# A change to a kernel

A Trainium2 kernel in Tile. Each change is traced through the code before it is run; then its result is given, and at the end why.

## The inputs

From the reference program:

~~~python
D_MODEL = 1024
BATCH = 1
SEQ = 1024
DEPTH = 1
MIX_WIDTH = D_MODEL
FOX_WIDTH = MIX_WIDTH // 2
FOX_HEAD_DIM = 64
FOX_HEADS = FOX_WIDTH // FOX_HEAD_DIM
GLA_WIDTH = MIX_WIDTH - FOX_WIDTH
GLA_HEADS = 4
GLA_VAL_DIM = GLA_WIDTH // GLA_HEADS
GLA_KEY_DIM = GLA_VAL_DIM // 2
GLA_KEY_WIDTH = GLA_HEADS * GLA_KEY_DIM
GLA_GATE_RANK = 16
GLA_GATE_TEMP = 16.0
GLA_CHUNK = 64
Q_BLOCK = 128
D_FF = ((8 * D_MODEL // 3 + 255) // 256) * 256
LN_EPS = 1e-5
RMS_EPS = 1e-6
N_MOD = 6
DEEPNORM_ALPHA = (2.0 * DEPTH) ** 0.25
DEEPNORM_BETA = (8.0 * DEPTH) ** -0.25
IN_SPLITS = [
    FOX_WIDTH,
    FOX_WIDTH,
    FOX_WIDTH,
    FOX_HEADS,
    GLA_KEY_WIDTH,
    GLA_KEY_WIDTH,
    GLA_WIDTH,
    GLA_GATE_RANK,
    GLA_WIDTH,
]
IN_WIDTH = sum(IN_SPLITS)
kernel_name = "hymba_fox_gla_deepnorm_adaln_layer"
_drawn_inputs = setup_inputs
def setup_inputs(seed: int = 0) -> dict:
    key = jax.random.key(seed)
    ks = jax.random.split(key, 17)
    f32 = jnp.float32
    nrm = lambda k, shape, s: (jax.random.normal(k, shape, f32) * s)
    return {
        "x": nrm(ks[0], (BATCH, SEQ, D_MODEL), 1.0),
        "c": nrm(ks[1], (BATCH, D_MODEL), 1.0),
        "w_c": nrm(ks[2], (D_MODEL, N_MOD * D_MODEL), 0.3 * D_MODEL ** -0.5),
        "b_c": nrm(ks[3], (N_MOD * D_MODEL,), 0.02),
        "w_in": nrm(ks[4], (D_MODEL, IN_WIDTH), D_MODEL ** -0.5),
        "b_f": nrm(ks[5], (FOX_HEADS,), 0.1),
        "w_a2": nrm(ks[6], (GLA_GATE_RANK, GLA_KEY_WIDTH), GLA_GATE_RANK ** -0.5),
        "b_a": nrm(ks[7], (GLA_KEY_WIDTH,), 0.1),
        "g_gla": 1.0 + nrm(ks[8], (GLA_WIDTH,), 0.02),
        "w_o": nrm(ks[9], (MIX_WIDTH, D_MODEL), DEEPNORM_BETA * MIX_WIDTH ** -0.5),
        "ln1_g": 1.0 + nrm(ks[10], (D_MODEL,), 0.02),
        "ln1_b": nrm(ks[11], (D_MODEL,), 0.02),
        "w_gate": nrm(ks[12], (D_MODEL, D_FF), D_MODEL ** -0.5),
        "w_up": nrm(ks[13], (D_MODEL, D_FF), D_MODEL ** -0.5),
        "w_down": nrm(ks[14], (D_FF, D_MODEL), DEEPNORM_BETA * D_FF ** -0.5),
        "ln2_g": 1.0 + nrm(ks[15], (D_MODEL,), 0.02),
        "ln2_b": nrm(ks[16], (D_MODEL,), 0.02),
    }
def setup_inputs(seed=0):
    import zlib
    import numpy as np
    out = dict(_drawn_inputs(seed))
    spreads = {}
    factors = {'b_f': 27.486,
     'b_a': 4.432,
     'g_gla': 21.652,
     'ln1_g': 2.77,
     'ln1_b': 2.673,
     'ln2_g': 23.059,
     'ln2_b': 23.18}
    for name, (base, spread) in spreads.items():
        noise = np.random.default_rng([zlib.crc32(name.encode()), seed]).standard_normal(out[name].shape)
        drawn = base * np.exp(spread * noise) if base else spread * noise
        out[name] = jnp.asarray(drawn.astype(out[name].dtype))
    for name, factor in factors.items():
        out[name] = (out[name] * factor).astype(out[name].dtype)
    return out
~~~

## The kernel

This version passes the check below. Parts that the changes do not touch are left out, as marked.

~~~python
from contextlib import ExitStack, nullcontext
import concourse.bass as bass
import concourse.tile as tile
from concourse import bass_utils, mybir
from concourse.masks import make_identity
from concourse._compat import with_exitstack
F32 = mybir.dt.float32
F32R = mybir.dt.float32r
U8 = mybir.dt.uint8
I32 = mybir.dt.int32
AF = mybir.ActivationFunctionType
ALU = mybir.AluOpType
P = 128
D = 1024
S = 1024
NK = D // P
NT = S // P
FOX_H = 8
GLA_H = 4
GATE_TEMP = 16.0
D_FF = 2816
NF = D_FF // P
LN_EPS = 1e-5
RMS_EPS = 1e-6
ALPHA = 2.0 ** 0.25
C_FQ, C_FK, C_FV, C_FF = 0, 512, 1024, 1536
C_GQ, C_GK, C_GV, C_GA, C_GR = 1544, 1800, 2056, 2568, 2584
# ... lines 28 to 49 left out
):
# ... lines 51 to 53 left out
    cp = ctx.enter_context(tc.tile_pool(name="consts", bufs=1))
    wp = ctx.enter_context(tc.tile_pool(name="weights", bufs=3))
    sp = ctx.enter_context(tc.tile_pool(name="slots", bufs=1))
    mp = ctx.enter_context(tc.tile_pool(name="small", bufs=2))
    psum1 = ExitStack()
    pp = psum1.enter_context(tc.tile_pool(name="psum_a", bufs=1, space=bass.MemoryType.PSUM))
    dp = ctx.enter_context(tc.tile_pool(name="scratch", bufs=1, space=bass.MemoryType.DRAM))
    uid = [0]
    def nm(s):
        uid[0] += 1
        return f"{s}_{uid[0]}"
    def slot(i, shape=(1024,), dt=F32, name="t"):
        return sp.tile([P, *shape], dt, tag=f"s{i}", name=nm(name))
    def bank(tag, name="ps"):
        return pp.tile([P, 512], F32, tag=tag, name=nm(name))
    def wide(tag, name="pw"):
        return pp.tile([P, 1024], F32, tag=tag, name=nm(name))
    def wtile(kind, shape, dt):
        return wp.tile([P, *shape], dt, tag=kind, name=nm(kind))
    def split(dst_hi, dst_lo, src):
        nc.scalar.copy(dst_hi, src)
        return nc.vector.tensor_tensor(dst_lo, src, dst_hi.bitcast(F32), op=ALU.subtract).ins
    def load_split(shape, src):
        raw = wtile("raw", shape, F32)
        nc.sync.dma_start(raw, src)
        hi = wtile("hi", shape, F32R)
        lo = wtile("lo", shape, F32R)
        split(hi, lo, raw)
        return hi, lo
    def mm3(ps, lh, ll, rh, rl, start, stop):
        nc.tensor.matmul(ps, lh, rh, start=start, stop=False)
        nc.tensor.matmul(ps, lh, rl, start=False, stop=False)
        nc.tensor.matmul(ps, ll, rh, start=False, stop=stop)
    ident = cp.tile([P, P], F32, name="ident")
    make_identity(nc, ident)
    ones = cp.tile([P, 1], F32, name="ones")
    nc.vector.memset(ones, 1.0)
    ones_r = cp.tile([P, 1], F32R, name="ones_r")
    nc.vector.tensor_copy(ones_r, ones)
    half_neg = cp.tile([P, 4], F32, name="half_neg")
# ... lines 94 to 99 left out
    cols = cp.tile([P, 56], F32, name="cols")
# ... lines 101 to 104 left out
    vcol = cp.tile([P, 24], F32, name="vcol")
    mcol = cp.tile([P, 6, 8], F32, name="mcol")
    cmask_f = mp.tile([P, P], F32, tag="mh", name="cmask_f", bufs=1)
# ... lines 108 to 111 left out
    cmask = cp.tile([P, P], U8, name="cmask")
# ... lines 113 to 116 left out
    CHUNKS = ((0, 1), (1, 1), (2, 2), (4, 2), (6, 2))
# ... lines 118 to 121 left out
        ts_ = []
# ... lines 123 to 130 left out
    def load_x(ci):
        j0, nj = CHUNKS[ci]
        w = nj * P
        tper = 8 // nj
        ts_ = []
        for g in range(nj):
            t = slot(28 + 2 * (ci % 2) + g, (tper, w), name="xb")
            nc.sync.dma_start(
                t, xr[g * tper * P : (g + 1) * tper * P, j0 * P : j0 * P + w].rearrange("(t p) n -> p t n", p=P)
            )
            ts_.append(t)
        return ts_
    def load_w(j):
        raw = wtile("raw", (384,), F32)
        nc.sync.dma_start(raw, w_in[j * P : (j + 1) * P, C_GQ : C_GQ + 384])
        return raw
    last = {}
    def after(key):
        return tc.issue_after(last[key]) if key in last else nullcontext()
# ... lines 150 to 156 left out
            wh = wtile("hi", (384,), F32R)
            wl = wtile("lo", (384,), F32R)
# ... lines 159 to 161 left out
        acc = slot((37, 32)[ci % 2], (2, w), name="macc")
# ... lines 163 to 212 left out
        for j, wh, wl, hi, lo in res:
# ... lines 214 to 258 left out
    def pbank(n=4):
        pb[0] += 1
        return bank(f"b{pfirst[0] + pb[0] % n}", "acc")
    def load_feat(col):
        return load_split((NK, P), w_in[:, col : col + P].rearrange("(k p) n -> p k n", p=P))
    def proj_half(w, dst, h, scale, nb):
        hs = slice(h * 512, (h + 1) * 512)
        ps = pbank(nb)
        for k in range(NK):
            mm3(ps, w[0][:, k, :], w[1][:, k, :], uh[k][:, hs], ul[k][:, hs], k == 0, k == NK - 1)
        if scale == 1.0:
            nc.scalar.copy(dst[:, hs], ps)
        else:
            nc.scalar.mul(dst[:, hs], ps, scale)
    def proj_feat(col, dst, scale, nb):
        w = load_feat(col)
        for h in range(2):
            proj_half(w, dst, h, scale, nb)
# ... lines 277 to 295 left out
    grow_d = dp.tile([4, D], F32, name="grow_d")
    def mod_rest(m):
        acc = slot(28 + m % 2, name="wacc")
# ... lines 299 to 310 left out
        hi = slot(37, dt=F32R, name="ah")
        lo = slot(35, dt=F32R, name="al")
# ... lines 313 to 325 left out
    def mod_cols():
        rows = wtile("raw", (P,), F32)[0:16]
        nc.sync.dma_start(rows, grow_d[1:3, :].rearrange("m (k p) -> (m k) p", p=P))
        ps = bank("b7", "mcs")
        nc.tensor.transpose(ps[:, 0:16], rows, ident[0:16, 0:16])
        nc.vector.tensor_tensor(mcol[:, 2, :], ps[:, 0:8], cols[:, 24:32], op=ALU.add)
        nc.vector.scalar_tensor_tensor(mcol[:, 3, :], ps[:, 8:16], 1.0, cols[:, 32:40], op0=ALU.add, op1=ALU.add)
        nc.vector.tensor_tensor(mcol[:, 4, :], vcol[:, 16:24], mcol[:, 3, :], op=ALU.mult)
        nc.vector.tensor_tensor(mcol[:, 4, :], mcol[:, 2, :], mcol[:, 4, :], op=ALU.add)
        nc.vector.tensor_tensor(mcol[:, 5, :], mcol[:, 3, :], vcol[:, 8:16], op=ALU.mult)
# ... lines 336 to 338 left out
    ga_tok = cp.tile([P, NT, 16], F32, tag="tok", name="ga_tok")
    def gv_t(t):
        return gv[t // 2][:, t % 2, :]
    def evac_gv0(t, ps):
        nc.scalar.copy(gv_t(t)[:, 0:264], ps[:, 0:264])
    def evac_gv1(t, ps):
        nc.scalar.copy(gv_t(t)[:, 264:512], ps[:, 0:248])
        nc.scalar.copy(ga_tok[:, t, :], ps[:, 248:264])
# ... lines 347 to 353 left out
    def gr_t(t):
        return gr[t // 2][:, t % 2, :]
    def evac_gr(h):
        def f(t, ps):
            nc.scalar.activation(gr_t(t)[:, h * 256 : (h + 1) * 256], ps[:, 0:256], AF.Silu)
            if h == 1:
                nc.gpsimd.tensor_tensor(gr_t(t), gr_t(t), ggb, op=ALU.mult)
        return f
# ... lines 362 to 365 left out
    def log_sigmoid(pss, bias, t0, t1, t2, n=P):
        for h in range(2):
            hs = slice(h * 512, (h + 1) * 512)
            nc.vector.tensor_scalar(t0[0:n, hs], pss[h][0:n, :], bias, 0.0, op0=ALU.add, op1=ALU.min)
            nc.scalar.activation(t1[0:n, hs], pss[h][0:n, :], AF.Abs, bias=bias, scale=1.0)
        nc.scalar.activation(t1[0:n], t1[0:n], AF.Exp, scale=-1.0)
        nc.vector.tensor_scalar(t2[0:n], t1[0:n], 1.0, None, op0=ALU.add)
        nc.vector.scalar_tensor_tensor(t1[0:n], t2[0:n], 1.0, t1[0:n], op0=ALU.subtract, op1=ALU.subtract)
        nc.scalar.activation(t2[0:n], t2[0:n], AF.Ln)
        nc.vector.tensor_tensor(t0[0:n], t0[0:n], t2[0:n], op=ALU.subtract)
        nc.vector.tensor_tensor(t0[0:n], t0[0:n], t1[0:n], op=ALU.add)
    wa2 = slot(36, (256,), dt=F32R, name="wa2")[0:80]
    m1 = cp.tile([P, 512], F32, tag="m1", name="m1")
    nc.gpsimd.memset(wa2.bitcast(F32), 0.0)
    wa2f = wtile("raw", (256,), F32)[0:16]
# ... lines 381 to 384 left out
    rmask = cp.tile([P, S], F32, tag="c4b", name="rmask")
    nc.gpsimd.memset(rmask, 1.0)
    nc.gpsimd.memset(rmask.rearrange("p (n t) -> p n t", t=64)[:, :, 0:1], 0.0)
    gbuf = cp.tile([P, 1024], F32, tag="c4a", name="gbuf")
# ... lines 389 to 391 left out
    ssq = cp.tile([P, 2, NT, 2], F32, name="ssq")
    rms = cp.tile([P, 2, NT, 2], F32, name="rms")
    dec = cp.tile([P, 2, 16], F32, name="dec")
    dec12 = cp.tile([P, 2, 8], F32, name="dec12")
    gaT = cp.tile([80, S], F32R, tag="c4c", name="gaT")
# ... lines 397 to 401 left out
        hs = slice(h * 512, (h + 1) * 512)
# ... lines 403 to 405 left out
    def ch(t, i):
        return t.rearrange("p (n c t) -> p n c t", c=2, t=64)[:, :, i, :]
    gtmp = []
    for p in range(2):
        gtmp.append([slot(i, name="gt") for i in ((30, 31, 33), (28, 29, 32))[p]])
# ... lines 411 to 420 left out
        bl = t1.rearrange("p (n t) -> p n t", t=64)[:, :, 63:64]
# ... lines 422 to 445 left out
    def gla_pair(p, n):
# ... lines 447 to 468 left out
        if n < NT - 1:
            kt = bank("b6", "kt")
            nc.tensor.transpose(kt[:, 0:P], gk[p][:, ns], ident)
            kts = mp.tile([P, P], F32, tag="kts", name=nm("kts"))
# ... lines 473 to 481 left out
        sq = mp.tile([P, P], F32, tag="mh", name=nm("sq"), bufs=1)
# ... lines 483 to 494 left out
    FQ_SLOT = {0: (34, 35), 1: (36, 37), 2: (28, 29), 3: (30, 31)}
# ... lines 496 to 503 left out
                def f(w=w, col=col, dst=dst, scale=scale, h=h):
                    if not w:
                        w.append(load_feat(col))
                    proj_half(w[0], dst, h, scale, 2)
# ... lines 508 to 520 left out
    pp = ctx.enter_context(tc.tile_pool(name="psum_b", bufs=1, space=bass.MemoryType.PSUM))
    pfirst[0] = 2
    fv = [slot(16 + i, (2, 512), name="fv") for i in range(4)]
    ff_tok = cp.tile([P, NT, 8], F32, tag="tok", name="ff_tok")
    def fv_t(t):
        return fv[t // 2][:, t % 2, :]
    def evac_fv0(t, ps):
        nc.scalar.copy(fv_t(t)[:, 0:264], ps[:, 0:264])
    def evac_fv1(t, ps):
        nc.scalar.copy(fv_t(t)[:, 264:512], ps[:, 0:248])
        nc.scalar.copy(ff_tok[:, t, :], ps[:, 248:256])
    proj_tok(C_FV, 264, 2, evac_fv0)
    proj_tok(C_FV + 264, 256, 2, evac_fv1)
    bf = cp.tile([8, 1], F32, name="bf")
# ... lines 535 to 537 left out
        ps = bank(f"b{h}", "fps")
# ... lines 539 to 541 left out
    f0, f1, f2 = slot(30, name="f0"), slot(31, name="f1"), cp.tile([P, S], F32, tag="c4b", name="f2")
# ... lines 543 to 546 left out
    nd = cp.tile([40, S], F32R, tag="c4a", name="nd")
    nc.scalar.copy(nd[0:8], f1[0:8])
    nc.vector.tensor_tensor(nd[32:40], f1[0:8], nd[0:8].bitcast(F32), op=ALU.subtract)
    smask = cp.tile([P, S], F32, tag="c4b", name="smask")
# ... lines 551 to 556 left out
    def gla_transposed(h):
        if not ogh:
            for i in range(4):
                ogh.append(slot(2 * i, dt=F32R, name="ogh"))
                ogl.append(slot(2 * i + 1, dt=F32R, name="ogl"))
        hs = slice(h * 512, (h + 1) * 512)
        for k in range(4):
            ps = bank(f"b{k % 2}", "ogt")
            for t in range(4):
                nc.tensor.transpose(ps[:, t * P : (t + 1) * P], gr_t(4 * h + t)[:, k * P : (k + 1) * P], ident)
            split(ogh[k][:, hs], ogl[k][:, hs], ps)
    rp_d = dp.tile([S, D], F32, name="rp_d")
    gm = wtile("raw", (D,), F32)
    nc.sync.dma_start(gm, grow_d[0, :].partition_broadcast(P))
    xbuf = cp.tile([P, 2, 512], F32, tag="c4c", name="xbuf")
    xlast = cp.tile([P, 512], F32, tag="m1", name="xlast")
    wo_g = {}
    xt, yt = [], []
    def wo_load(r0, h, slots=None):
        raw = wtile("raw", (2, 512), F32)
        hs = slice(h * 512, (h + 1) * 512)
        nc.sync.dma_start(raw, w_o[r0 : r0 + 256, hs].rearrange("(k p) n -> p k n", p=P))
        for k in range(2):
            nc.gpsimd.tensor_tensor(raw[:, k, :], raw[:, k, :], gm[:, hs], op=ALU.mult)
        if slots is None:
            hi, lo = wtile("hi", (2, 512), F32R), wtile("lo", (2, 512), F32R)
        else:
            hi, lo = [slot(i, (2, 512), dt=F32R, name="wo") for i in slots]
        split(hi, lo, raw)
        return hi, lo
    def x_load(n):
        if n < 2 * NT:
            h, t = divmod(n, NT)
            b = xbuf[:, n % 3, :] if n % 3 < 2 else xlast
            nc.sync.dma_start(b, xr[t * P : (t + 1) * P, h * 512 : (h + 1) * 512])
            xt.append(b)
    def x_store():
        if yt:
            h, t, b = yt.pop()
            nc.sync.dma_start(rp_d[t * P : (t + 1) * P, h * 512 : (h + 1) * 512], b)
    def woproj_gla(h, t):
        if h not in wo_g:
            wo_g[h] = [wo_load(512 + g * 256, h) for g in range(2)]
        n = h * NT + t
        if n == 0:
            x_load(0)
            x_load(1)
        ts = slice(t * P, (t + 1) * P)
        ps = bank("b3", "yg")
        for k in range(4):
            wh, wl = wo_g[h][k // 2]
            ins = nc.tensor.matmul(ps, ogh[k][:, ts], wh[:, k % 2, :], start=k == 0, stop=False)
            if k == 0:
                last["yg"] = ins.ins
            nc.tensor.matmul(ps, ogh[k][:, ts], wl[:, k % 2, :], start=False, stop=False)
            ins = nc.tensor.matmul(ps, ogl[k][:, ts], wh[:, k % 2, :], start=False, stop=k == 3)
        with after("yg"):
            x_store()
        b = xt[n]
        nc.vector.scalar_tensor_tensor(b, b, ALPHA, ps, op0=ALU.mult, op1=ALU.add)
        yt.append((h, t, b))
        with tc.issue_after(ins.ins):
            x_load(n + 2)
    stk = {}
    def new_stack(par, slots):
        a1, b1, a2, b2 = [slot(i, dt=F32R, name="stk") for i in slots]
        z = 64 - 64 * par
        nc.gpsimd.memset(a2[z : z + 64].bitcast(F32), 0.0)
        nc.gpsimd.memset(b2[z : z + 64].bitcast(F32), 0.0)
        nc.gpsimd.memset(a2[z : z + 2].bitcast(F32), 1.0)
        nc.gpsimd.memset(b2[z : z + 4].bitcast(F32), -1.0)
        stk[par] = (a1, a2, b1, b2)
    def fox_stack(h):
        par = h % 2
        fq, fk = fqk[h // 2]
        a1, a2, b1, b2 = stk[par]
        r = slice(64 * par, 64 * par + 64)
        o = slice(64 - 64 * par, 128 - 64 * par)
        z = 64 - 64 * par
        nc.gpsimd.tensor_scalar(a1[r], fq[r], 1.0, 1.0, op0=ALU.mult, op1=ALU.mult)
        nc.gpsimd.tensor_scalar(b1[r], fk[r], 1.0, 1.0, op0=ALU.mult, op1=ALU.mult)
        nc.vector.tensor_tensor(a1[o], fq[r], a1[r].bitcast(F32), op=ALU.subtract)
        nc.vector.tensor_tensor(b2[r], fk[r], b1[r].bitcast(F32), op=ALU.subtract)
        nc.sync.dma_start(a2[r].bitcast(F32), a1[r].bitcast(F32))
        nc.sync.dma_start(b1[o].bitcast(F32), b1[r].bitcast(F32))
# ... lines 642 to 644 left out
    PSLOT = (10, 11, 12, 13, 14, 15, 34, 35)
    OS = ((26, 27), (36, 37), (28, 29), (30, 31))
    pcount = [0]
    tcount = [0]
    def fox_scores(hp, i):
        n = (2 * i + 2) * P
        ps_ = []
        for j in range(2):
            for par in range(2):
                a1, a2, b1, b2 = stk[par]
                qb = 2 * i + j
                qs = slice(qb * P, (qb + 1) * P)
                nk = (qb + 1) * P
                sc = wide(f"w{par}", "sc")
                for c0 in range(0, n, 512):
                    cs = slice(c0, min(c0 + 512, n))
                    nc.tensor.matmul(sc[:, cs], a1[:, qs], b1[:, cs], start=True, stop=False)
                    lastsc[(hp, i)] = nc.tensor.matmul(sc[:, cs], a2[:, qs], b2[:, cs], start=False, stop=True)
                t = slot(PSLOT[pcount[0] % len(PSLOT)], name="pr")
                pcount[0] += 1
                sm = mp.tile([P, 4], F32, tag="sm", name=nm("sm"), bufs=8)
                nc.vector.tensor_tensor_reduce(
                    t[:, 0:nk], sc[:, 0:nk], smask[:, S - nk : S], op0=ALU.add, op1=ALU.min,
                    scale=-1.0, scalar=3e38, accum_out=sm[:, 0:1],
                )
# ... lines 670 to 679 left out
    def fox_values(hp, i, ps_):
        pv = bank("b2", "pv")
        for kk in range(i + 1):
            pt = slot(24 + tcount[0] % 2, (2, 512), name="pt")
            tcount[0] += 1
            for par in range(2):
                tr = bank(f"b{par}", "tr")
                for a in range(2):
                    for j in range(2):
                        nc.tensor.transpose(
                            tr[:, a * 256 + j * P : a * 256 + (j + 1) * P],
                            ps_[2 * j + par][:, (2 * kk + a) * P : (2 * kk + a + 1) * P],
                            ident,
                        )
                nc.scalar.copy(pt[:, par, :], tr)
            for a in range(2):
                kb = 2 * kk + a
                for par in range(2):
                    h = 2 * hp + par
                    nc.tensor.matmul(
                        pv[64 * par : 64 * par + 64, 0:256],
                        fv_t(kb)[:, 64 * h : 64 * h + 64],
                        pt[:, par, a * 256 : (a + 1) * 256],
                        start=kb == 0,
                        stop=kb == 2 * i + 1,
                    )
        qs = slice(i * 256, (i + 1) * 256)
        split(ofh[hp][:, qs], ofl[hp][:, qs], pv[:, 0:256])
    ofh, ofl = [], []
    new_stack(0, (20, 21, 22, 23))
# ... lines 710 to 717 left out
    def tmp512(name):
        tc2[0] += 1
        return cp.tile([P, 512], F32, tag=("c4a", "c4b")[tc2[0] % 2], name=nm(name))
    def bcast(i, v, name):
        t = slot(i, name=name)
        nc.sync.dma_start(t, v.partition_broadcast(P))
        return t
    def ln_stats(r, half, bs):
        nc.vector.bn_stats(bs[:, half, :], r[:, half * 512 : (half + 1) * 512])
    def ln_scale(bs):
        mv = mp.tile([P, 4], F32, tag="mv", name=nm("mv"), bufs=4)
        nc.vector.bn_aggr(mv[:, 0:2], bs)
        nc.vector.tensor_scalar(mv[:, 1:2], mv[:, 1:2], LN_EPS, None, op0=ALU.add)
        nc.gpsimd.tensor_tensor(mv[:, 2:3], mv[:, 1:2], half_neg[:, 0:1], op=ALU.pow)
        return mv
    def new_bs(n=2):
        return mp.tile([P, n, 6], F32, tag="bs", name=nm("bs"), bufs=4)
    z_d = dp.tile([S, D], F32, name="z_d")
    XS = ((0, 1, 2, 3), (20, 21, 22, 23))
    def mixer_loads(half):
        rt = []
        for q in range(4):
            t = 4 * half + q
            r = slot(XS[half][q], name="r")
            nc.sync.dma_start(r, rp_d[t * P : (t + 1) * P, :])
            rt.append(r)
        return rt
    def mixer_weights(half, h):
        return [
            wo_load(g * 256, h, (10 + 2 * g, 11 + 2 * g) if (half, h) == (1, 1) else None) for g in range(2)
        ]
    UNIT_BANKS = {1: ("b3",), 2: ("b3", "w0", "w1"), 3: ("b2", "b3")}
    ybank = [0]
    def mixer_units(half, rt):
        bs = [new_bs() for q in range(4)]
        wf = {}
        def unit(h, q, nb):
            hs = slice(h * 512, (h + 1) * 512)
            if h not in wf:
                wf[h] = mixer_weights(half, h)
            ts = slice((4 * half + q) * P, (4 * half + q + 1) * P)
            r = rt[q]
            ybank[0] += 1
            tag = UNIT_BANKS[nb][ybank[0] % len(UNIT_BANKS[nb])]
            ps = wide(tag, "yo")[:, 0:512] if tag[0] == "w" else bank(tag, "yo")
            for k in range(4):
                wh, wl = wf[h][k // 2]
                nc.tensor.matmul(ps, ofh[k][:, ts], wh[:, k % 2, :], start=k == 0, stop=False)
                nc.tensor.matmul(ps, ofh[k][:, ts], wl[:, k % 2, :], start=False, stop=False)
                last["yo"] = nc.tensor.matmul(ps, ofl[k][:, ts], wh[:, k % 2, :], start=False, stop=k == 3).ins
            nc.vector.tensor_tensor(r[:, hs], r[:, hs], ps, op=ALU.add)
            ln_stats(r, h, bs[q])
            if h == 1:
                mv = ln_scale(bs[q])
                nc.vector.scalar_tensor_tensor(
                    mv[:, 3:4], mv[:, 0:1], -1.0, mv[:, 2:3], op0=ALU.mult, op1=ALU.mult
                )
                nc.scalar.activation(r, r, AF.Identity, bias=mv[:, 3:4], scale=mv[:, 2:3])
                nc.sync.dma_start(z_d[ts, :], r)
        return [(lambda nb, h=h, q=q: unit(h, q, nb)) for h in range(2) for q in range(4)]
    NJ = NK // 2
    A1_F = (14, 15, 34, 35)
    A1_HL = ((8, 9), (16, 17), (18, 19), (32, 33))
    S_HL = ((0, 1, 2, 24, 10), (11, 12, 13, 26, 27), (28, 29, 30, 31, 36), (20, 21, 22, 23, 37))
    opnd = {}
    def u2_rows(rt, k, dst, tag):
        ps = bank(tag, "u2p")
        for q in range(4):
            nc.tensor.transpose(ps[:, q * P : (q + 1) * P], rt[q][:, k * P : (k + 1) * P], ident)
        nc.scalar.activation(dst, ps, AF.Identity, bias=mcol[:, 4, k : k + 1], scale=mcol[:, 5, k : k + 1])
    af = []
    def first_operands(rt):
        ops = []
        for j in range(NJ):
            t = slot(A1_F[j], (2, 512), name="af")
            for a in range(2):
                u2_rows(rt, j + NJ * a, t[:, a, :], f"b{a}")
            hi = slot(A1_HL[j][0], (2, 512), dt=F32R, name="a1h")
            lo = slot(A1_HL[j][1], (2, 512), dt=F32R, name="a1l")
            split(hi, lo, t)
            af.append(t)
            ops.append((hi, lo))
        for a, name in ((0, "A11"), (1, "A12")):
            opnd[name] = [(h[:, a, :], l[:, a, :]) for h, l in ops]
    def put(ops, name, i, src):
        t = slot(i, (2, 512), dt=F32R, name=name.lower())
        last["lo"] = split(t[:, 0, :], t[:, 1, :], src)
        ops[name].append((t[:, 0, :], t[:, 1, :]))
    def second_rows(rt):
        xs = []
        for j in range(NJ):
            if j < 3:
                x2 = cp.tile([P, 2, 512], F32, tag=("c4a", "c4b", "c4c")[j], name=nm("x2"))
            else:
                x2 = wtile("raw", (2, 512), F32)
            xs.append(x2)
        for j in range(NJ):
            for a in range(2):
                u2_rows(rt, j + NJ * a, xs[j][:, a, :], ("b0", "b1", "b2", "b3")[2 * (j % 2) + a])
        return xs
    def second_operands(xs):
        ops = {n: [] for n in ("A22", "S1", "S2", "S3", "S4")}
        def stage(name, i, out, x, y, op, key):
            with after(key):
                for j in range(NJ):
                    if op is None:
                        ins = None
                    else:
                        ins = nc.vector.tensor_tensor(out(j), x(j), y(j), op=op)
                        last["s" + name] = ins.ins
                    put(ops, name, S_HL[j][i], out(j))
        a11, a12 = (lambda j: af[j][:, 0, :]), (lambda j: af[j][:, 1, :])
        a21, a22 = (lambda j: xs[j][:, 0, :]), (lambda j: xs[j][:, 1, :])
        stage("S3", 0, a11, a11, a21, ALU.subtract, "t")
        stage("S1", 1, a21, a21, a22, ALU.add, "sS3")
        stage("A22", 4, a22, None, None, None, "sS1")
        stage("S2", 2, a22, a22, a11, ALU.subtract, "lo")
        stage("S4", 3, a12, a12, a22, ALU.subtract, "sS2")
        opnd.update(ops)
    def load_gate(f):
        g = wtile("raw", (NK, P), F32)
        nc.sync.dma_start(g, w_gate[:, f * P : (f + 1) * P].rearrange("(k p) n -> p k n", p=P))
        return g
    def load_up(f):
        u = wtile("raw", (NK, P), F32) if f == 0 else slot((4, 5)[f % 2], (NK, P), name="u")
        nc.sync.dma_start(u, w_up[:, f * P : (f + 1) * P].rearrange("(k p) n -> p k n", p=P))
        return u
    def first_weights(g, w, slots=None):
        if slots is None:
            gh, gl = wtile("hi", (2, NJ, P), F32R), wtile("lo", (2, NJ, P), F32R)
        else:
            gh, gl = [slot(i, (2, NJ, P), dt=F32R, name="b1") for i in slots]
        split(gh.rearrange("p a k n -> p (a k) n"), gl.rearrange("p a k n -> p (a k) n"), g)
        w["B11"], w["B21"] = (gh[:, 0], gl[:, 0]), (gh[:, 1], gl[:, 1])
    def sum_weights(f, g, u, w):
        b = slot((3, 25)[f % 2], (2, NJ, P), dt=F32R, name="b22")
        split(b[:, 0], b[:, 1], u[:, NJ:NK])
        w["B22"] = (b[:, 0], b[:, 1])
        nc.vector.tensor_tensor(g[:, 0:NJ], u[:, 0:NJ], g[:, 0:NJ], op=ALU.subtract)
        nc.vector.tensor_tensor(u[:, 0:NJ], u[:, NJ:NK], u[:, 0:NJ], op=ALU.subtract)
        nc.vector.tensor_tensor(u[:, NJ:NK], u[:, NJ:NK], g[:, 0:NJ], op=ALU.subtract)
        nc.vector.tensor_tensor(g[:, NJ:NK], g[:, NJ:NK], u[:, NJ:NK], op=ALU.subtract)
        for raw, n0, n1 in ((u, "T3", "T2"), (g, "T1", "T4")):
            h, l = wtile("hi", (NK, P), F32R), wtile("lo", (NK, P), F32R)
            last["t"] = split(h, l, raw)
            w[n0], w[n1] = (h[:, 0:NJ], l[:, 0:NJ]), (h[:, NJ:NK], l[:, NJ:NK])
    def product(ps, w, a, start):
        for j in range(NJ):
            wh, wl = w[0][:, j, :], w[1][:, j, :]
            ah, al = a[j]
            for i, (x, y) in enumerate(((wh, ah), (wh, al), (wl, ah))):
                nc.tensor.matmul(
                    ps, x, y, start=start and j == 0 and i == 0, stop=j == NJ - 1 and i == 2,
                    skip_group_check=not start,
                )
    h_d = [dp.tile([2, P, S], F32, name=f"h_d{i}") for i in range(NF // 2)]
    def group_parts(f, w):
        par = f % 2
        if par == 0:
            c11s[0] = wide(f"w{f // 2 % 2}", "gu")
        c11 = c11s[0][:, par * 512 : (par + 1) * 512]
        st_ = {}
        def p1():
            product(c11, w["B11"], opnd["A11"], True)
        def p2():
            if f == 2:
                st_["p1"] = cp.tile([P, 512], F32, tag="m1", name="p1c")
            else:
                st_["h"] = slot(6 + par, (2, 512), name="hf")
                st_["p1"] = st_["h"][:, 0, :]
            nc.scalar.copy(st_["p1"], c11)
            product(c11, w["B21"], opnd["A12"], False)
        def p754():
            if f == 2:
                st_["h"] = slot(6 + par, (2, 512), name="hf")
            h = st_["h"]
            x_ = st_["x"] = bank("b0", "gx")
            product(x_, w["T3"], opnd["S3"], True)
            nc.scalar.copy(h[:, 1, :], x_)
            y_ = st_["y"] = bank("b1", "gy")
            product(y_, w["T1"], opnd["S1"], True)
            nc.vector.tensor_tensor(h[:, 1, :], y_, h[:, 1, :], op=ALU.add)
            product(x_, w["T4"], opnd["A22"], False)
        def p63():
            x_, y_, h = st_["x"], st_["y"], st_["h"]
            z_ = bank(("b2", "b3")[par], "gz")
            product(z_, w["T2"], opnd["S2"], True)
            u = h[:, 0, :]
            nc.vector.tensor_tensor(u, z_, st_["p1"], op=ALU.add)
            g = slot(HG[par], (2, 512), name="sg")
            nc.vector.tensor_tensor(g[:, 1, :], x_, u, op=ALU.add)
            nc.vector.tensor_tensor(h[:, 1, :], h[:, 1, :], u, op=ALU.add)
            nc.scalar.activation(g[:, 0, :], c11, AF.Silu)
            nc.scalar.activation(g[:, 1, :], g[:, 1, :], AF.Silu)
            product(y_, w["B22"], opnd["S4"], False)
            nc.vector.tensor_tensor(u, y_, u, op=ALU.add)
            nc.vector.tensor_tensor(h, g, h, op=ALU.mult)
            nc.sync.dma_start(h_d[f // 2][f % 2, :, :], h.rearrange("p a n -> p (a n)"))
        return p1, p2, p754, p63
    c11s = [None]
    HG = (14, 15)
    ROWS = ((0, 1, 2, 3), (10, 11, 12, 13))
    HRAW, HHI, HLO = (34, 35), (8, 16, 18), (9, 17, 19)
    NKEEP = 3
    KEPT = ((26, 27, 28, 29, 30, 31), (20, 21, 22, 23, 36, 37), (32, 33, 24, 25, 4, 5))
    pc = [0]
    def rows_in(half):
        rt = []
        for q in range(4):
            t = 4 * half + q
            r = slot(ROWS[half][q], name="r2")
            nc.sync.dma_start(r, z_d[t * P : (t + 1) * P, :])
            nc.gpsimd.tensor_tensor(r, r, l1g, op=ALU.mult)
            nc.gpsimd.tensor_tensor(r, r, l1b, op=ALU.add)
            rt.append(r)
        return rt
    def ffn_down(half, between=()):
        last = half == 1
        between = list(between)
        wides = [wide(f"w{i}", "dn") for i in range(2)]
        acc = []
        for q in range(4):
            for d in range(2):
                if q < 2:
                    acc.append(wides[q][:, d * 512 : (d + 1) * 512])
                else:
                    acc.append(bank(f"b{2 * (q - 2) + d}", "dn"))
        def load_h(i, hi, lo):
            raw = slot(HRAW[pc[0] % 2], (2, 512), name="hr")
            nc.sync.dma_start(raw, h_d[i][:, :, half * 512 : (half + 1) * 512].rearrange("f p n -> p f n"))
            split(hi, lo, raw)
        def mms(i, q, d, h, w):
            qs = slice(q * P, (q + 1) * P)
            for a in range(2):
                hh, hl, wh, wl = h[0][:, a, qs], h[1][:, a, qs], w[0][:, a, :], w[1][:, a, :]
                ps = acc[2 * q + d]
                nc.tensor.matmul(ps, hh, wh, start=i == 0 and a == 0, stop=False)
                nc.tensor.matmul(ps, hh, wl, start=False, stop=False)
                nc.tensor.matmul(ps, hl, wh, start=False, stop=i == NF // 2 - 1 and a == 1)
        def w_src(i, d):
            return w_down[i * 256 : (i + 1) * 256, d * 512 : (d + 1) * 512].rearrange("(k p) n -> p k n", p=P)
        for i in range(NF // 2 - NKEEP):
            n = pc[0] % 3
            h = (slot(HHI[n], (2, 512), dt=F32R, name="hh"), slot(HLO[n], (2, 512), dt=F32R, name="hl"))
            load_h(i, *h)
            pc[0] += 1
            w = [load_split((2, 512), w_src(i, d)) for d in range(2)]
            for q in range(4):
                for d in range(2):
                    mms(i, q, d, h, w[d])
            if between:
                between.pop(0)()
        kept = []
        for n in range(NKEEP):
            i = NF // 2 - NKEEP + n
            ks = KEPT[n]
            h = (slot(ks[0], (2, 512), dt=F32R, name="kh"), slot(ks[1], (2, 512), dt=F32R, name="kl"))
            load_h(i, *h)
            pc[0] += 1
            w = []
            for d in range(2):
                raw = wtile("raw", (2, 512), F32)
                nc.sync.dma_start(raw, w_src(i, d))
                hi = slot(ks[2 + 2 * d], (2, 512), dt=F32R, name="kwh")
                lo = slot(ks[3 + 2 * d], (2, 512), dt=F32R, name="kwl")
                split(hi, lo, raw)
                w.append((hi, lo))
            kept.append((i, h, w))
        rt = rows[half]
        for q in range(4):
            bs = new_bs()
            for d in range(2):
                hs = slice(d * 512, (d + 1) * 512)
                for i, h, w in kept:
                    mms(i, q, d, h, w[d])
                tmp = tmp512("tmp")
                nc.vector.tensor_tensor(tmp, acc[2 * q + d], gf[:, hs], op=ALU.mult)
                nc.vector.scalar_tensor_tensor(
                    rt[q][:, hs], rt[q][:, hs], ALPHA, tmp, op0=ALU.mult, op1=ALU.add
                )
                ln_stats(rt[q], d, bs)
            out_norm(half, q, rt[q], bs)
    def out_norm(half, q, r, bs):
        mv = ln_scale(bs)
        t = 4 * half + q
        nc.vector.scalar_tensor_tensor(r, r, mv[:, 0:1], l2g, op0=ALU.subtract, op1=ALU.mult)
        for h in range(2):
            hs = slice(h * 512, (h + 1) * 512)
            if half == 1 and q < 3:
                nc.scalar.mul(r[:, hs], r[:, hs], mv[:, 2:3])
                nc.gpsimd.tensor_tensor(r[:, hs], r[:, hs], l2b[:, hs], op=ALU.add)
            else:
                nc.vector.scalar_tensor_tensor(
                    r[:, hs], r[:, hs], mv[:, 2:3], l2b[:, hs], op0=ALU.mult, op1=ALU.add
                )
            nc.sync.dma_start(outr[t * P : (t + 1) * P, hs], r[:, hs])
    fills = [(h, t) for h in range(2) for t in range(NT)]
# ... lines 1015 to 1019 left out
    late = []
    for idx, (hp, i) in enumerate(steps):
        cur = nxt
        if i == 3 and hp + 1 < FOX_H // 2:
            fox_stack(2 * hp + 2)
            fox_stack(2 * hp + 3)
# ... lines 1026 to 1030 left out
        if idx < len(nfill):
            for _ in range(nfill[idx]):
                with (tc.issue_after(lastsc[(2, 2)].ins) if idx == 11 else nullcontext()):
                    woproj_gla(*fills.pop(0))
        if not fills:
            x_store()
        if hp == 3 and i == 0:
            xa = mixer_loads(0)
            late = mixer_units(0, xa)
        fox_values(hp, i, cur)
        if hp == 3 and i >= 1:
            for _ in range(2 if i < 3 else 4):
                late.pop(0)(1 if i < 3 else 2)
    assert not fills and not late
    xb = mixer_loads(1)
    first_operands(xa)
# ... lines 1047 to 1060 left out
    with after("yo"):
# ... lines 1062 to 1066 left out
        gs[2][1]()
    for f in range(NF):
        if f < 3:
            p1, p2, p754, p63 = gs[f]
            w = ws[f]
            if f > 0:
                g = load_gate(f)
        else:
            w = {}
            g = load_gate(f)
            first_weights(g, w)
            p1, p2, p754, p63 = group_parts(f, w)
            p1()
        if f > 0:
            sum_weights(f, g, load_up(f), w)
        if f >= 3:
            p2()
        p754()
        p63()
    l1g = bcast(6, ln1_g, "l1g")
    l1b = bcast(7, ln1_b, "l1b")
    rows = {0: rows_in(0), 1: None}
    gf = bcast(14, grow_d[3, :], "gf")
    l2g = bcast(15, ln2_g, "l2g")
    l2b = cp.tile([P, D], F32, tag="c4c", name="l2b")
    nc.sync.dma_start(l2b, ln2_b.partition_broadcast(P))
    ffn_down(0)
    rows[1] = rows_in(1)
    ffn_down(1)
_INS = ['x', 'c', 'w_c', 'b_c', 'w_in', 'b_f', 'w_a2', 'b_a', 'g_gla', 'w_o', 'ln1_g', 'ln1_b', 'w_gate', 'w_up',
        'w_down', 'ln2_g', 'ln2_b']
_OUTS = [((1, 1024, 1024), 'float32')]
def kernel(**inputs):
    import numpy as _np
    import concourse.bacc as _bacc
    import concourse.tile as _tile
    from concourse import mybir as _mybir
    from concourse.bass_utils import run_bass_kernel_spmd as _run
    nc = _bacc.Bacc("TRN2", target_bir_lowering=False, num_devices=1)
    arrays, args = {}, []
    for name in _INS:
        a = _np.ascontiguousarray(inputs[name])
        arrays[f"in_{name}_dram"] = a
        args.append(nc.dram_tensor(f"in_{name}_dram", a.shape, _mybir.dt.from_np(a.dtype), kind="ExternalInput").ap())
    for i, (shape, dtype) in enumerate(_OUTS):
        dt = _mybir.dt.from_np(_np.dtype(dtype))
        args.append(nc.dram_tensor(f"out_{i}_dram", shape, dt, kind="ExternalOutput").ap())
    with _tile.TileContext(nc, schedule_with_timeline_sim=True) as tc:
        hymba_layer_kernel(tc, *args)
    r = _run(nc, [arrays], core_ids=[0])
# ... lines 1117 to 1119 left out
~~~

## The check

Each version is built for the chip and then run in the instruction-level simulator with its race detector on. The run must end, and the outputs must be finite and agree with the reference within bounds. A version can fail by a data race, a semaphore race, a deadlock, NaN or inf, wrong values, a read of memory that it has not written, or a refusal by the build. The simulator fills memory that was never written with NaN and refuses most reads of bytes that still belong to an earlier tile. Tile gives a tile its slot at its first write; tiles of one tag take their slots in the order in which the code first writes them, while other ready work may be reordered; a deadlock over slots is found when the kernel is built.

## Change 1, to the kernel above

~~~diff
--- before.py
+++ after.py
@@ -731,7 +731,7 @@
         nc.gpsimd.tensor_tensor(mv[:, 2:3], mv[:, 1:2], half_neg[:, 0:1], op=ALU.pow)
         return mv
     def new_bs(n=2):
-        return mp.tile([P, n, 6], F32, tag="bs", name=nm("bs"), bufs=4)
+        return mp.tile([P, n, 6], F32, tag="bs", name=nm("bs"), bufs=8)
     z_d = dp.tile([S, D], F32, name="z_d")
     XS = ((0, 1, 2, 3), (20, 21, 22, 23))
     def mixer_loads(half):
@@ -870,7 +870,39 @@
                     ps, x, y, start=start and j == 0 and i == 0, stop=j == NJ - 1 and i == 2,
                     skip_group_check=not start,
                 )
-    h_d = [dp.tile([2, P, S], F32, name=f"h_d{i}") for i in range(NF // 2)]
+    NI = NF // 2
+    NG = (NI + 1) // 2
+    a_d = [[dp.tile([2, P, S], F32, name=f"a_d{m}_{k}") for k in range(4)] for m in range(NG)]
+    t_d = [dp.tile([2, 2, P, D], F32, name=f"t_d{m}") for m in range(NG)]
+    hs_ = {}
+    def h_tile(f):
+        if f % 3 == 2:
+            h = cp.tile([P, 2, 512], F32, tag="c4a", name=nm("hf"))
+        else:
+            h = slot((6, 7)[f % 3], (2, 512), name="hf")
+        hs_[f] = h
+        return h
+    def h_sums(i):
+        e, o = hs_.pop(2 * i), hs_.pop(2 * i + 1)
+        s23 = slot(34, (2, 512), name="hs")
+        s4 = slot(35, (512,), name="hs")
+        nc.vector.tensor_tensor(s23[:, 1, :], e[:, 0, :], e[:, 1, :], op=ALU.subtract)
+        nc.vector.tensor_tensor(e[:, 1, :], o[:, 1, :], e[:, 1, :], op=ALU.add)
+        nc.vector.tensor_tensor(s23[:, 0, :], e[:, 1, :], e[:, 0, :], op=ALU.subtract)
+        nc.vector.tensor_tensor(s4, o[:, 0, :], s23[:, 0, :], op=ALU.subtract)
+        for k, t in enumerate((e, o, s23)):
+            nc.sync.dma_start(a_d[i // 2][k][i % 2, :, :], t.rearrange("p a n -> p (a n)"))
+        nc.sync.dma_start(a_d[i // 2][3][i % 2, :, 0:512], s4)
+    def w_sums(i):
+        w0, w1 = [cp.tile([P, 2, 512], F32, tag=t, name=nm("wd")) for t in ("c4b", "c4c")]
+        for k, w in enumerate((w0, w1)):
+            nc.sync.dma_start(w.rearrange("p a n -> p (a n)"), w_down[(2 * i + k) * P : (2 * i + k + 1) * P, :])
+        nc.vector.tensor_tensor(w0[:, 0, :], w0[:, 1, :], w0[:, 0, :], op=ALU.subtract)
+        nc.vector.tensor_tensor(w0[:, 1, :], w1[:, 1, :], w0[:, 1, :], op=ALU.subtract)
+        nc.vector.tensor_tensor(w1[:, 1, :], w1[:, 1, :], w0[:, 0, :], op=ALU.subtract)
+        nc.vector.tensor_tensor(w1[:, 0, :], w1[:, 0, :], w1[:, 1, :], op=ALU.subtract)
+        for k, w in enumerate((w0, w1)):
+            nc.sync.dma_start(t_d[i // 2][i % 2, k, :, :], w.rearrange("p a n -> p (a n)"))
     def group_parts(f, w):
         par = f % 2
         if par == 0:
@@ -883,13 +915,13 @@
             if f == 2:
                 st_["p1"] = cp.tile([P, 512], F32, tag="m1", name="p1c")
             else:
-                st_["h"] = slot(6 + par, (2, 512), name="hf")
+                st_["h"] = h_tile(f)
                 st_["p1"] = st_["h"][:, 0, :]
             nc.scalar.copy(st_["p1"], c11)
             product(c11, w["B21"], opnd["A12"], False)
         def p754():
             if f == 2:
-                st_["h"] = slot(6 + par, (2, 512), name="hf")
+                st_["h"] = h_tile(f)
             h = st_["h"]
             x_ = st_["x"] = bank("b0", "gx")
             product(x_, w["T3"], opnd["S3"], True)
@@ -912,14 +944,14 @@
             product(y_, w["B22"], opnd["S4"], False)
             nc.vector.tensor_tensor(u, y_, u, op=ALU.add)
             nc.vector.tensor_tensor(h, g, h, op=ALU.mult)
-            nc.sync.dma_start(h_d[f // 2][f % 2, :, :], h.rearrange("p a n -> p (a n)"))
+            if par == 1:
+                h_sums(f // 2)
         return p1, p2, p754, p63
     c11s = [None]
     HG = (14, 15)
-    ROWS = ((0, 1, 2, 3), (10, 11, 12, 13))
-    HRAW, HHI, HLO = (34, 35), (8, 16, 18), (9, 17, 19)
-    NKEEP = 3
-    KEPT = ((26, 27, 28, 29, 30, 31), (20, 21, 22, 23, 36, 37), (32, 33, 24, 25, 4, 5))
+    ROWS = ((28, 20, 1, 12), (29, 21, 10, 27))
+    HRAW, HHI, HLO = (32, 33, 18), (8, 16, 0), (9, 17, 11)
+    KEPT = {2: (31, 23, 3, 25), 3: (4, 5, 6, 7), 4: (34, 35, "c4a", 19), 5: (None,) * 4}
     pc = [0]
     def rows_in(half):
         rt = []
@@ -931,72 +963,108 @@
             nc.gpsimd.tensor_tensor(r, r, l1b, op=ALU.add)
             rt.append(r)
         return rt
-    def ffn_down(half, between=()):
-        last = half == 1
-        between = list(between)
-        wides = [wide(f"w{i}", "dn") for i in range(2)]
-        acc = []
+    def w_rows(odd, c):
+        def src(m, n):
+            v = w_down[4 * m * P : (4 * m + 2 * n) * P, c * 512 : (c + 1) * 512]
+            return v.rearrange("(i k p) n -> k p i n", k=2, p=P)[odd]
+        return src
+    def t_rows(k, c):
+        return lambda m, n: t_d[m][0:n, k, :, c * 512 : (c + 1) * 512].rearrange("i p n -> p i n")
+    def a_cols(k, c):
+        return lambda m, n: a_d[m][k][0:n, :, c * 512 : (c + 1) * 512].rearrange("i p n -> p i n")
+    def halves(ids):
+        return [slot(i, (2, 512), name="dc")[:, a, :] for i in ids for a in range(2)]
+    def any_tile(i, shape, dt, name):
+        if isinstance(i, str):
+            return cp.tile([P, *shape], dt, tag=i, name=nm(name))
+        return slot(i, shape, dt=dt, name=name)
+    def ffn_down():
+        wides = [wide(f"w{1 - i}", "dn") for i in range(2)]
+        sa = [wides[q // 2][:, (q % 2) * 512 : (q % 2 + 1) * 512] for q in range(4)]
+        sb = [bank(f"b{q}", "dn") for q in range(4)]
+        def group(m, asrc, bsrc, keep=False):
+            n = 2 if m < NG - 1 else NI - 2 * (NG - 1)
+            raw = slot(HRAW[pc[0] % 3], (n, 512), name="ar")
+            nc.sync.dma_start(raw, asrc(m, n))
+            braw = wtile("raw", (n, 512), F32)
+            nc.sync.dma_start(braw, bsrc(m, n))
+            if keep and n == 1:
+                at = cp.tile([P, 2, 512], F32R, tag="c4b", name=nm("ka"))
+                bt = cp.tile([P, 2, 512], F32R, tag="c4c", name=nm("kb"))
+                ah, al, bh, bl = at[:, 0:1, :], at[:, 1:2, :], bt[:, 0:1, :], bt[:, 1:2, :]
+            elif keep:
+                ah, al, bh, bl = [any_tile(i, (n, 512), F32R, "kp") for i in KEPT[m]]
+            else:
+                ah = slot(HHI[pc[0] % 3], (n, 512), dt=F32R, name="ah")
+                al = slot(HLO[pc[0] % 3], (n, 512), dt=F32R, name="al")
+                bh, bl = wtile("hi", (n, 512), F32R), wtile("lo", (n, 512), F32R)
+            split(ah, al, raw)
+            split(bh, bl, braw)
+            pc[0] += 1
+            return n, ah, al, bh, bl
+        def mms(ps, q, g, start, stop, new):
+            n, ah, al, bh, bl = g
+            qs = slice(q * P, (q + 1) * P)
+            for a in range(n):
+                tr = ((ah, bh), (ah, bl), (al, bh))
+                for i, (x, y) in enumerate(tr):
+                    nc.tensor.matmul(
+                        ps, x[:, a, qs], y[:, a, :], start=start and a == 0 and i == 0,
+                        stop=stop and a == n - 1 and i == 2, skip_group_check=not new,
+                    )
+        def product(banks, asrc, bsrc, new):
+            for m in range(NG):
+                g = group(m, asrc, bsrc)
+                for q in range(4):
+                    mms(banks[q], q, g, new and m == 0, m == NG - 1, new)
+        def add_rows(rt, bs, q, d, t):
+            hs = slice(d * 512, (d + 1) * 512)
+            nc.gpsimd.tensor_tensor(t, t, gf[:, hs], op=ALU.mult)
+            nc.vector.tensor_tensor(rt[q][:, hs], rt[q][:, hs], t, op=ALU.add)
+            ln_stats(rt[q], d, bs[q])
+        ra = rows_in(0)
+        product(sa, a_cols(0, 0), w_rows(0, 0), True)
+        c1 = halves((36, 37))
         for q in range(4):
-            for d in range(2):
-                if q < 2:
-                    acc.append(wides[q][:, d * 512 : (d + 1) * 512])
-                else:
-                    acc.append(bank(f"b{2 * (q - 2) + d}", "dn"))
-        def load_h(i, hi, lo):
-            raw = slot(HRAW[pc[0] % 2], (2, 512), name="hr")
-            nc.sync.dma_start(raw, h_d[i][:, :, half * 512 : (half + 1) * 512].rearrange("f p n -> p f n"))
-            split(hi, lo, raw)
-        def mms(i, q, d, h, w):
-            qs = slice(q * P, (q + 1) * P)
-            for a in range(2):
-                hh, hl, wh, wl = h[0][:, a, qs], h[1][:, a, qs], w[0][:, a, :], w[1][:, a, :]
-                ps = acc[2 * q + d]
-                nc.tensor.matmul(ps, hh, wh, start=i == 0 and a == 0, stop=False)
-                nc.tensor.matmul(ps, hh, wl, start=False, stop=False)
-                nc.tensor.matmul(ps, hl, wh, start=False, stop=i == NF // 2 - 1 and a == 1)
-        def w_src(i, d):
-            return w_down[i * 256 : (i + 1) * 256, d * 512 : (d + 1) * 512].rearrange("(k p) n -> p k n", p=P)
-        for i in range(NF // 2 - NKEEP):
-            n = pc[0] % 3
-            h = (slot(HHI[n], (2, 512), dt=F32R, name="hh"), slot(HLO[n], (2, 512), dt=F32R, name="hl"))
-            load_h(i, *h)
-            pc[0] += 1
-            w = [load_split((2, 512), w_src(i, d)) for d in range(2)]
+            nc.scalar.copy(c1[q], sa[q])
+        product(sb, a_cols(1, 0), w_rows(1, 0), True)
+        bsa = [new_bs() for q in range(4)]
+        for q in range(4):
+            nc.vector.tensor_tensor(c1[q], sb[q], c1[q], op=ALU.add)
+            add_rows(ra, bsa, q, 0, c1[q])
+        product(sa, a_cols(2, 0), t_rows(1, 1), False)
+        c2 = halves((2, 13))
+        for q in range(4):
+            nc.scalar.copy(c2[q], sa[q])
+        product(sb, a_cols(0, 1), t_rows(0, 0), True)
+        c5 = halves((36, 37))
+        for q in range(4):
+            nc.scalar.copy(c5[q], sb[q])
+        rb = rows_in(1)
+        product(sa, a_cols(2, 1), t_rows(0, 1), False)
+        bsb = [new_bs() for q in range(4)]
+        for q in range(4):
+            nc.vector.tensor_tensor(c5[q], sa[q], c5[q], op=ALU.add)
+            add_rows(rb, bsb, q, 1, c5[q])
+        product(sb, a_cols(3, 0), w_rows(1, 1), False)
+        for q in range(4):
+            nc.vector.tensor_tensor(c2[q], sb[q], c2[q], op=ALU.add)
+            add_rows(ra, bsa, q, 1, c2[q])
+            out_norm(0, q, ra[q], bsa[q])
+        asrc, bsrc = a_cols(1, 1), t_rows(1, 0)
+        for m in range(2):
+            g = group(m, asrc, bsrc)
             for q in range(4):
-                for d in range(2):
-                    mms(i, q, d, h, w[d])
-            if between:
-                between.pop(0)()
-        kept = []
-        for n in range(NKEEP):
-            i = NF // 2 - NKEEP + n
-            ks = KEPT[n]
-            h = (slot(ks[0], (2, 512), dt=F32R, name="kh"), slot(ks[1], (2, 512), dt=F32R, name="kl"))
-            load_h(i, *h)
-            pc[0] += 1
-            w = []
-            for d in range(2):
-                raw = wtile("raw", (2, 512), F32)
-                nc.sync.dma_start(raw, w_src(i, d))
-                hi = slot(ks[2 + 2 * d], (2, 512), dt=F32R, name="kwh")
-                lo = slot(ks[3 + 2 * d], (2, 512), dt=F32R, name="kwl")
-                split(hi, lo, raw)
-                w.append((hi, lo))
-            kept.append((i, h, w))
-        rt = rows[half]
+                mms(sa[q], q, g, False, False, False)
+        kept = [group(m, asrc, bsrc, True) for m in range(2, NG)]
         for q in range(4):
-            bs = new_bs()
-            for d in range(2):
-                hs = slice(d * 512, (d + 1) * 512)
-                for i, h, w in kept:
-                    mms(i, q, d, h, w[d])
-                tmp = tmp512("tmp")
-                nc.vector.tensor_tensor(tmp, acc[2 * q + d], gf[:, hs], op=ALU.mult)
-                nc.vector.scalar_tensor_tensor(
-                    rt[q][:, hs], rt[q][:, hs], ALPHA, tmp, op0=ALU.mult, op1=ALU.add
-                )
-                ln_stats(rt[q], d, bs)
-            out_norm(half, q, rt[q], bs)
+            for g in kept:
+                mms(sa[q], q, g, False, g is kept[-1], False)
+            t = slot(30, (512,), name="tmp") if q % 2 else tmpb
+            nc.vector.tensor_tensor(t, sa[q], gf[:, 0:512], op=ALU.mult)
+            nc.vector.tensor_tensor(rb[q][:, 0:512], rb[q][:, 0:512], t, op=ALU.add)
+            ln_stats(rb[q], 0, bsb[q])
+            out_norm(1, q, rb[q], bsb[q])
     def out_norm(half, q, r, bs):
         mv = ln_scale(bs)
         t = 4 * half + q
@@ -1083,16 +1151,18 @@
             p2()
         p754()
         p63()
-    l1g = bcast(6, ln1_g, "l1g")
-    l1b = bcast(7, ln1_b, "l1b")
-    rows = {0: rows_in(0), 1: None}
-    gf = bcast(14, grow_d[3, :], "gf")
-    l2g = bcast(15, ln2_g, "l2g")
-    l2b = cp.tile([P, D], F32, tag="c4c", name="l2b")
-    nc.sync.dma_start(l2b, ln2_b.partition_broadcast(P))
-    ffn_down(0)
-    rows[1] = rows_in(1)
-    ffn_down(1)
+        if f >= 2 and f % 2 == 0:
+            w_sums(f // 2 - 1)
+    w_sums(NI - 1)
+    l1g = bcast(14, ln1_g, "l1g")
+    l1b = bcast(15, ln1_b, "l1b")
+    nc.scalar.mul(l1g, l1g, ALPHA)
+    nc.scalar.mul(l1b, l1b, ALPHA)
+    gf = bcast(22, grow_d[3, :], "gf")
+    l2g = bcast(24, ln2_g, "l2g")
+    l2b = bcast(26, ln2_b, "l2b")
+    tmpb = cp.tile([P, 512], F32, tag="m1", name="tmpb")
+    ffn_down()
 _INS = ['x', 'c', 'w_c', 'b_c', 'w_in', 'b_f', 'w_a2', 'b_a', 'g_gla', 'w_o', 'ln1_g', 'ln1_b', 'w_gate', 'w_up',
         'w_down', 'ln2_g', 'ln2_b']
 _OUTS = [((1, 1024, 1024), 'float32')]
~~~

### Trace

1. Hunks.
- `new_bs`: tag `bs`, 4 to 8 buffers.
- `h_d` gives way to DRAM `a_d` (6×4 of [2,P,S]) and `t_d` (6 of [2,2,P,D]); `h_tile` rotates s6, s7, c4a; `h_sums` uses s34, s35; `w_sums` uses c4b, c4c.
- `p2`, `p754` call `h_tile`.
- `p63` calls `h_sums` on odd f; new `ROWS`, `HRAW`, `HHI`, `HLO`, `KEPT`.
- `ffn_down` becomes seven products into `sa` (w1, w0) and `sb` (b0–b3).
- Tail: `w_sums` calls, ALPHA folded into `l1g`/`l1b`, constants in s14, s15, s22, s24, s26, `tmpb` in m1.

2. Algebra. Per i: A11=e0, A21=e1, A12=o0, A22=o1; B11, B12 are the halves of `w0`, B21, B22 of `w1`.
`h_sums`: `s23[:,1]`=A11−A21=S3; `e[:,1]`=A22+A21=S1; `s23[:,0]`=S1−A11=S2; `s4`=A12−S2=S4.
`w_sums`: `w0`=(B12−B11=T1, B22−B12=T3); `w1[:,1]`=B22−T1=T2; `w1[:,0]`=B21−T2=−T4.
Products: `sa`=A11·B11=P1; `sb`=A12·B21=P2; C11=P1+P2 goes to `ra`, d=0. `sa`+=S2·T2 gives U2, copied to `c2`. `sb`=S1·T1=P5, copied to `c5`. `sa`+=S3·T3 gives U3; U3+P5=C22 goes to `rb`, d=1. `sb`+=S4·B22; U2+P5+P3=C12 goes to `ra`, d=1. Last, `sa`+=A22·(B21−T2). Check: U3=A11B11+(A21+A22−A11)(B22−B12+B11)+(A11−A21)(B22−B12)=A21B11+A22·T2; adding A22(B21−T2) leaves A21B11+A22B21=C21. The Winograd form is exact, and operands still pass through `split`.
Residual: z·(αg)+αb equals α(zg+b), matching the plain add in `add_rows`.

3. Indices. NI=11, NG=6, n=2 for m<5, n=11−10=1 for m=5. `w_rows` at m=0: rows 0:512, i=2, k=2, p=128; at m=5: rows 2560:2816, i=1. `a_d[5][k][0:1]` and `t_d[5][0:1]` are written for i=10; index 1 is never read. `a_d[..][3]` has only columns 0:512 written and only `a_cols(3, 0)` reads it. `w_sums` runs i=0..9 at f=2..20, then `w_sums(NI - 1)`: all eleven.

4. PSUM bits. Each `sa[q]`, `sb[q]` is 512 fp32, one whole bank; eight banks as in the old layout. The Trainium skill, "PSUM — Partial Sum Buffer", says a first matmul clears written-bits only in the bank holding its output and that a synchronised read in mid-group is allowed. After the `start=True` product every column's bit is set, so `new=False` products add. Transposes all precede `ffn_down`, so nothing clears the bits between.

5. Slot order in the gate/up loop: can a tile need a slot whose holder is read later in the code? Lines 1047–1066, which build `gs` and call some `p2`, are left out; only `gs[2][1]()` shows. Old code had f=0 in s6, f=1 in s7, and f=2 deferred to `p754`; f=0 and f=1 keep these slots. h(2) takes c4a at `p754(2)`. The earlier holder is `xs[0]`, whose last readers are the `put` splits and `stage("S4", ...)` in `second_operands`, which fills `opnd["S3"]` needed by `p754(0)`, so it stands earlier in the code. h(3)→s6 at `p2(3)`, after `h_sums(0)` in `p63(1)` read h0. h(4)→s7, h(5)→c4a after `h_sums(1)` in `p63(3)`, h(6)→s6 likewise; h(8)→c4a after `h_sums(2)`; h(20)→c4a, h(21)→s6, after `h_sums(8)` and `h_sums(9)`. At most three h tiles are live. s34/s35 held `af[2]`, `af[3]`, last read in `second_operands`; c4b/c4c held `xs[1]`, `xs[2]`, same place. Every holder is finished earlier in the code.

6. Slots in `ffn_down`. The S operands occupy 0,1,2,24,10,11,12,13,26,27,28–31,36,20–23,37, all last read in `p63(21)`, ahead of their new users. Long-lived new tiles: `ra` 28,20,1,12; `rb` 29,21,10,27; constants 14,15,22,24,26; `c1`/`c5` 36,37; `c2` 2,13. Rotating: 32,33,18; 8,16,0; 9,17,11. `KEPT`: 31,23,3,25; 4–7; 34,35,c4a,19; c4b, c4c for m=5, where `keep and n == 1` is taken first, so the `None` entries are never used. `tmp`: 30. No number appears twice. `c5` is written after the last `add_rows` read of `c1`. s14/s15 follow `g` of f=20, 21; `l1g` is last read in `rows_in(1)` and the slots are not reused. s30 serves q=1 and q=3, the first released after its add. `tmpb` in m1 follows `p1c`, read in `p63(2)`, and is written before its read. The `raw` tag holds each `braw` only until its `split`.

7. `halves`. `slot(i, (2, 512), name="dc")[:, a, :] for i in ids for a in range(2)` calls `slot` inside both loops, so each half is a separate tile. `halves((36, 37))` yields tags s36, s36, s37, s37, and `sp` has `bufs=1`. So `c1[0]` and `c1[1]` compete for one slot. This corrects step 6, which counted one tile per number.

8. Following it. `nc.scalar.copy(c1[0], sa[0])` takes s36. `nc.scalar.copy(c1[1], sa[1])` needs s36, freed only after `c1[0]`'s last reader, the vector add in `add_rows(ra, bsa, 0, 0, c1[0])`. That needs `sb[0]` complete, so all six groups of `product(sb, a_cols(1, 0), ...)`, whose `split` runs `nc.scalar.copy` on ScalarE, later in the code. These splits use other tags and do not depend on `c1`; as ready work they may be scheduled ahead of the blocked copy. Then `sb` completes, `c1[0]` is consumed, s36 frees, `c1[1]` copies. `c1[2]`/`c1[3]` go the same way. The next `sa` product only waits. No cycle for `c1`.

9. `c2`: tags s2, s2, s13, s13. `c2[0]` is written from `sa[0]` (U2) and last read after `product(sb, a_cols(3, 0), ...)`. `c2[1]`'s copy of `sa[1]` waits for that release. `product(sa, a_cols(2, 1), ...)` overwrites `sa[1]` and must follow that copy. Its matmuls on `sa[1]` for m=0 read `ah` of group pc=24, slot s8, so s8 stays held. Groups pc=27 (same product, m=3) and pc=30 (`a_cols(3, 0)`, m=0) also use `HHI[0]`=s8, and same-tag tiles are first written in code order. So: pc=30 waits on pc=27, which waits on release of pc=24, which waits on the matmul into `sa[1]`, which waits on the `c2[1]` copy, which waits on release of `c2[0]`, which waits on `sb[0]` from pc=30 onward. The cycle is closed by data and slots alone; reordering cannot break it. The three-buffer `hi`/`lo` tags close it as well.

10. `c5` has a similar loop: `c5[1]`'s copy of `sb[1]` waits on `c5[0]`, read after `sa[0]` finishes pc=24..29, which step 9 blocks at pc=27.

11. Remaining places. `bs`: eight live at once, `bufs=8` suffices, 256 bytes more. GpSimd operands in `add_rows` are SBUF. Vector adds take at most one PSUM input each. ScalarE and VectorE reads of one bank are separated by matmuls that Tile orders.

12. Weighing. Algebra, indices and PSUM bits hold. The slot cycle of step 9 exists on every schedule and is met at build, before any value is computed. The forecast is a deadlock over slots s2 and s8, found when the kernel is built.

Verdict before the run: it deadlocks (chance of passing: 4 in 100).

### Result

The version deadlocked.

~~~text
DeadlockException: Deadlock detected!
Tile dc_1448_9318 (needed by I-9322, InstTensorCopy from kernel.py::1038) is waiting for a slot of tag 's2' of pool 'slots' (bufs=1); all of that tag's slots are held by dc_1447_9317.
Tile dc_1450_9320 (needed by I-9324, InstTensorCopy from kernel.py::1038) is waiting for a slot of tag 's13' of pool 'slots' (bufs=1); all of that tag's slots are held by dc_1449_9319.
Tile ar_1535_9777 (needed by I-9778, InstDMACopy from kernel.py::988) is waiting for a slot of tag 's32' of pool 'slots' (bufs=1); all of that tag's slots are held by ar_1513_9661.
Tile dc_1488_9530 (needed by I-9534, InstTensorCopy from kernel.py::1042) is waiting for a slot of tag 's36' of pool 'slots' (bufs=1); all of that tag's slots are held by dc_1487_9529.
Tile ar_1541_9813 (needed by I-9814, InstDMACopy from kernel.py::988) is waiting for a slot of tag 's33' of pool 'slots' (bufs=1); all of that tag's slots are held by ar_1519_9697.
Tile dc_1490_9532 (needed by I-9536, InstTensorCopy from kernel.py::1042) is waiting for a slot of tag 's37' of pool 'slots' (bufs=1); all of that tag's slots are held by dc_1489_9531.
Tile ah_1515_9665 (needed by I-9669, InstTensorCopy from kernel.py::74) is waiting for a slot of tag 's8' of pool 'slots' (bufs=1); all of that tag's slots are held by ah_1497_9557.
Tile hi_1517_9667 (needed by I-9671, InstTensorCopy from kernel.py::74) is waiting for a slot of tag 'hi' of pool 'weights' (bufs=3); all of that tag's slots are held by hi_1499_9559, hi_1505_9595, hi_1511_9631.
Tile ar_1547_9849 (needed by I-9850, InstDMACopy from kernel.py::988) is waiting for a slot of tag 's18' of pool 'slots' (bufs=1); all of that tag's slots are held by ar_1525_9733.
Tile ah_1521_9701 (needed by I-9705, InstTensorCopy from kernel.py::74) is waiting for a slot of tag 's16' of pool 'slots' (bufs=1); all of that tag's slots are held by ah_1503_9593.
[cut]
~~~

## Trying a fix

Steps 7 to 10 found this fault. The printed waits for s2, s13, s36 and s37, each held by the preceding `dc` tile, are the paired tiles from `halves`; the waits on s8 and `hi` follow. The message is cut. One tile per number is needed.

~~~diff
--- before.py
+++ after.py
@@ -974,5 +974,6 @@
         return lambda m, n: a_d[m][k][0:n, :, c * 512 : (c + 1) * 512].rearrange("i p n -> p i n")
     def halves(ids):
-        return [slot(i, (2, 512), name="dc")[:, a, :] for i in ids for a in range(2)]
+        ts = [slot(i, (2, 512), name="dc") for i in ids]
+        return [t[:, a, :] for t in ts for a in range(2)]
     def any_tile(i, shape, dt, name):
         if isinstance(i, str):
~~~

Both halves of a number now share one tile, so no copy waits for its neighbour's last read. `c5` needs s36 and s37 only after the `add_rows` calls on `c1`, which stand earlier. Space is unchanged, since each tag already held (2, 512). The products recount to the right four quadrants, and the kept slots are distinct. What remains is a hidden second fault, a left-out line, or rounding of the operand sums against the bounds. Chance of passing: 87 in 100.

The patched version passed the check.

The run confirms that one tile per number in `halves` removes the deadlock, and that no second fault shows in the check; the patched version was not run on a chip. The patch cures the fault for the check. It gives up nothing of the change: the seven products and the half-tile copies stay, and no order is added.

## Why change 1 failed

The rule that decides the case comes from the code and the check's terms: a tag with `bufs=1` holds one live tile, and a view made by a separate `slot` call is a separate tile. Before the change, the old `ffn_down` read its sums straight from PSUM through `tmp512`, and it never needed two tiles of one `slots` tag at the same time.

On a chip. The build stops while the instructions are being ordered, so no program exists and nothing reaches a chip.

The trace in hindsight. Step 7 decided it by finding two tiles per tag in `halves`; step 9 closed the cycle through `s2` and `s8`, with `pc` 24, 27 and 30 correct on recount. Step 10 overstates in "a similar loop": `c5[0]` is freed after groups 24 to 29, which need nothing from `c5[1]`, so these waits last only because of the `c2` cycle. No `c1` wait shows in the printed part, which agrees with step 8.

Step 6 is false in "all last read in `p63(21)`": S3, S1 and A22 are last read in `p754(21)`, which leaves the order safe. Its "No number appears twice" holds for the listed numbers, but the step counted one tile per number, as step 7 corrected. Step 9 says the product "overwrites `sa[1]`"; with `new` False it adds, and the ordering is the same. Step 5 rested partly on left-out lines; the patched version, unchanged there, bears out its slot order, and its outputs agree with the algebra of step 2 in the simulator.

To carry over. When a helper hands out views of a pool tile from a comprehension, check whether the allocating call sits inside the inner loop. Then count the live tiles per tag against `bufs` and follow the last reader of the first tile for a cycle.
